# A change to a kernel

A Trainium2 kernel in Tile for eight cores. Each change is traced through the code before it is run; then its result is given, and at the end why.

## The inputs

From the reference program:

~~~python
D_MODEL = 1024
BATCH = 1
SEQ = 1024
DEPTH = 1
HEAD_DIM = 64
ROPE_THETA = 10000.0
NORM_EPS = 1e-6
NEG_INF = -1e30
BIG = 1e4
NSA_HEADS = 8
NSA_KV_HEADS = 2
NSA_GROUP = NSA_HEADS // NSA_KV_HEADS
CMP_BLOCK = 32
CMP_STRIDE = 16
CMP_HIDDEN = 256
SLC_BLOCK = 64
SLC_TOPN = 8
SLC_LOCAL = 2
WINDOW = 512
NSA_QCHUNK = 64
DSA_HEADS = 8
IDX_HEADS = 4
IDX_DIM = 64
DSA_TOPK_MAX = 256
DSA_QCHUNK = 128
D_FF = -(-8 * D_MODEL // (3 * 256)) * 256
IN_SPLIT = (
    NSA_HEADS * HEAD_DIM,
    NSA_KV_HEADS * HEAD_DIM,
    NSA_KV_HEADS * HEAD_DIM,
    NSA_KV_HEADS * HEAD_DIM,
    NSA_KV_HEADS * HEAD_DIM,
    NSA_KV_HEADS * HEAD_DIM,
    NSA_KV_HEADS * HEAD_DIM,
    3 * NSA_HEADS,
    DSA_HEADS * HEAD_DIM,
    HEAD_DIM,
    HEAD_DIM,
    IDX_HEADS * IDX_DIM,
    IDX_DIM,
    IDX_HEADS,
    2 * D_MODEL,
)
D_IN = sum(IN_SPLIT)
kernel_name = 'hybrid_nsa_dsa_gated_block'
_drawn_inputs = setup_float32
def setup_float32(seed: int = 0) -> dict:
    key = jax.random.key(0)
    ks = jax.random.split(key, 17)
    f32 = jnp.float32
    def w(k, shape, fan_in):
        return jax.random.normal(k, shape, f32) * fan_in ** -0.5
    def gain(k, shape):
        return 1.0 + 0.05 * jax.random.normal(k, shape, f32)
    return {
        'x': jax.random.normal(ks[0], (BATCH, SEQ, D_MODEL), f32),
        'norm_mix': gain(ks[1], (DEPTH, D_MODEL)),
        'w_in': w(ks[2], (DEPTH, D_MODEL, D_IN), D_MODEL),
        'cmp_pos_k': 0.1 * jax.random.normal(ks[3], (DEPTH, CMP_BLOCK, HEAD_DIM), f32),
        'cmp_w1_k': w(ks[4], (DEPTH, CMP_BLOCK * HEAD_DIM, CMP_HIDDEN), CMP_BLOCK * HEAD_DIM),
        'cmp_w2_k': w(ks[5], (DEPTH, CMP_HIDDEN, HEAD_DIM), CMP_HIDDEN),
        'cmp_pos_v': 0.1 * jax.random.normal(ks[6], (DEPTH, CMP_BLOCK, HEAD_DIM), f32),
        'cmp_w1_v': w(ks[7], (DEPTH, CMP_BLOCK * HEAD_DIM, CMP_HIDDEN), CMP_BLOCK * HEAD_DIM),
        'cmp_w2_v': w(ks[8], (DEPTH, CMP_HIDDEN, HEAD_DIM), CMP_HIDDEN),
        'w_branch_nsa': w(ks[9], (DEPTH, NSA_HEADS * HEAD_DIM, D_MODEL), NSA_HEADS * HEAD_DIM),
        'w_branch_dsa': w(ks[10], (DEPTH, DSA_HEADS * HEAD_DIM, D_MODEL), DSA_HEADS * HEAD_DIM),
        'w_out': w(ks[11], (DEPTH, D_MODEL, D_MODEL), D_MODEL),
        'norm_ffn': gain(ks[12], (DEPTH, D_MODEL)),
        'w_gate': w(ks[13], (DEPTH, D_MODEL, D_FF), D_MODEL),
        'w_up': w(ks[14], (DEPTH, D_MODEL, D_FF), D_MODEL),
        'w_down': w(ks[15], (DEPTH, D_FF, D_MODEL), D_FF),
        'norm_final': gain(ks[16], (D_MODEL,)),
    }
def setup_float32(seed=0):
    import zlib
    import numpy as np
    out = dict(_drawn_inputs(seed))
    spreads = {}
    factors = {'norm_mix': 3.323, 'cmp_pos_k': 8.0, 'cmp_pos_v': 3.856, 'norm_ffn': 3.703}
    for name, (base, spread) in spreads.items():
        noise = np.random.default_rng([zlib.crc32(name.encode()), seed]).standard_normal(out[name].shape)
        drawn = base * np.exp(spread * noise) if base else spread * noise
        out[name] = __import__('jax').numpy.asarray(drawn.astype(out[name].dtype))
    for name, factor in factors.items():
        out[name] = (out[name] * factor).astype(out[name].dtype)
    return out
def setup_inputs():
    return {k: jnp.asarray(v).astype(jnp.bfloat16) for k, v in setup_float32(0).items()}
~~~

## The kernel

This version passes the check below. Parts that the changes do not touch are left out, as marked.

~~~python
import ml_dtypes
import numpy as np
from concourse import bass, mybir
from concourse.libnrt import PhysicalAddress, get_dma_mask_from_physical
from concourse.replica_groups import logical_to_physical_core_id
F32 = mybir.dt.float32
F16 = mybir.dt.float16
BF = mybir.dt.bfloat16
U16 = mybir.dt.uint16
I32 = mybir.dt.int32
AF = mybir.ActivationFunctionType
OP = mybir.AluOpType
AX = mybir.AxisListType
NEG = -30000.0
S = 1024
TOPK = 256
def input_shard_spec():
    return {}
def _tables():
    half = 32
    inv = (10000.0 ** (-np.arange(half, dtype=np.float32) / half)).astype(np.float32)
    ang = np.arange(S, dtype=np.float32)[:, None] * inv[None, :]
# ... lines 23 to 35 left out
    add = np.where(~adm, -1e30, np.where(forced, 1e4, 0.0)).astype(np.float32)
    hmr = np.tile((np.arange(4)[None, :] == (np.arange(128) // 32)[:, None]).astype(np.float32), (8, 1))
    io8 = np.tile(np.arange(1, 9, dtype=np.float32)[None, :], (1024, 1))
# ... lines 39 to 54 left out
    for pp in range(128):
        e4[pp, pp // 32, :, pp % 32] = 1.0
    ident = np.eye(128, dtype=np.float16)
    par = np.zeros((128, 2, 64), np.float16)
    for pp in range(128):
        par[pp, pp % 2, pp // 2] = 1.0
    pick = np.zeros((128, 2, 2, 32), np.float16)
    for pp in range(128):
        h, i = pp // 32, pp % 32
        pick[pp, h % 2, h // 2, i] = 1.0
    c16 = np.concatenate([ident, e4.reshape(128, 512), par.reshape(128, 128), pick.reshape(128, 128)], axis=1)
    return cs, small.astype(np.float32), cneg, c16, kst.reshape(512, S), qst
def kernel(tc, ins, outs):
# ... lines 68 to 79 left out
    P_ = tc.tile_pool(name="persist", bufs=1)
    W_ = tc.tile_pool(name="wts", bufs=9)
    PS_ = tc.tile_pool(name="ps", bufs=1, space=bass.MemoryType.PSUM)
    AT = tc.tile_pool(name="att", bufs=1, side="right")
    with P_ as sb, W_ as wp, PS_ as ps:
        at = AT.__enter__()
        EP = tc.tile_pool(name="early", bufs=1)
# ... lines 87 to 90 left out
        def wload(view, shape, wp=wp, ahead=2):
            t = wp.tile([128, 4096], BF, name="w", tag="w")
            n = shape[0] * shape[1]
            v = t[:, 0:n].rearrange("p (k c) -> p k c", k=shape[0])
            hk = shape[0] // 2
            for a, b in ((0, hk), (hk, shape[0])) if n > 2048 else ((0, shape[0]),):
                d = sp.dma_start(out=v[:, a:b, :], in_=view[:, a:b, :])
                if len(wq) >= ahead:
                    tc.add_manual_dep(d.ins, wq[-ahead].ins.name, dep, reason="pace")
                wq.append(d)
            return v
        def big(name="big"):
            return ps.tile([128, 1024], F32, name=name, tag="big", bufs=2)
        def bank(name="st"):
            return ps.tile([128, 512], F32, name=name, tag="st", bufs=3)
        def trb(shape, dt=F16, name="tr"):
            return ps.tile(shape, dt, name=name, tag="st", bufs=3)
        def bc(ap, axis, shape):
            return ap.unsqueeze(axis).to_broadcast(shape)
        xk = tp.tile([128, 1024], BF, name="xk", tag="a1")
        xq = sb.tile([128, 1024], BF, name="xq")
        sp.dma_start(out=xk[:], in_=x[bass.ds(pid * 128, 128), :])
        gmix = tp.tile([128, 1024], BF, name="gmix", tag="a2")
# ... lines 114 to 116 left out
        c16 = sb.tile([128, 896], F16, name="c16")
        sp.dma_start(out=c16[:], in_=d_c16[:, :])
        csk = tp.tile([128, 96], F32, name="csk")
        small = sb.tile([128, 205], F32, name="small")
        cneg = at.tile([128, 1024], F16, name="cneg")
        r2 = at.tile([128, 8, 640], F16, name="r2")
        qall = at.tile([128, 6, 512], F16, name="qall")
        qtail = at.tile([128, 2, 256], F16, name="qtail")
        ident = c16[:, 0:128]
        E4 = c16[:, 128:640]
        par = c16[:, 640:768].rearrange("p (a b) -> p a b", a=2)
# ... lines 128 to 134 left out
        eps = sb.tile([128, 1], F32, name="eps")
        pool.memset(eps[:], 1e-6)
        warm0 = sb.tile([128, 1], F32, name="warm0")
        act.activation(out=warm0[:], in_=eps[:], func=AF.Sqrt)
        def wcols(a, b):
            return w_in.rearrange("(k p) c -> p k c", p=128)[:, :, a:b]
# ... lines 141 to 146 left out
        w2 = tp.tile([128, 2, 2, 64], BF, name="w2")
        post = tp.tile([128, 2, 16], BF, name="post")
# ... lines 149 to 159 left out
        for c in range(2):
            sp.dma_start(out=qtail[64:128, c, :], in_=d_qst[:, 512:768])
        wG = [wload(wcols(2268 + 512 * c, 2268 + 512 * (c + 1)), (8, 512)) for c in range(4)]
        wbr = [wload(ins[n][0].rearrange("(k p) c -> p k c", p=128), (4, 1024)) for n in ("w_branch_nsa", "w_branch_dsa")]
        wo_v = ins["w_out"][0].rearrange("(k p) c -> p k c", p=128)
        wo = [wload(wo_v[:, 4 * a:4 * a + 4, :], (4, 1024)) for a in range(2)]
        def rsqrt_(ss, tag, newton):
            y = tp.tile([128, 4], F32, name="rs_y", tag=tag + "y")
            act.activation(out=y[:, 0:1], in_=ss, func=AF.Sqrt, scale=1.0 / 1024, bias=eps[:, 0:1])
            dve.reciprocal(out=y[:, 1:2], in_=y[:, 0:1])
            if not newton:
                return y[:, 1:2]
            v = tp.tile([128, 1], F32, name="rs_v", tag=tag + "v")
            dve.tensor_scalar(out=v[:], in0=ss, scalar1=1.0 / 1024, scalar2=1e-6, op0=OP.mult, op1=OP.add)
            dve.scalar_tensor_tensor(out=y[:, 2:3], in0=y[:, 1:2], scalar=v[:, 0:1], in1=y[:, 1:2], op0=OP.mult, op1=OP.mult)
            dve.tensor_scalar(out=y[:, 2:3], in0=y[:, 2:3], scalar1=-0.5, scalar2=1.5, op0=OP.mult, op1=OP.add)
            dve.tensor_tensor(out=y[:, 3:4], in0=y[:, 2:3], in1=y[:, 1:2], op=OP.mult)
            return y[:, 3:4]
        def mm(out, terms, first=True, last=True):
            n = len(terms)
            for i, (l, r_) in enumerate(terms):
                pe.matmul(out, lhsT=l, rhs=r_, start=(first and i == 0), stop=(last and i == n - 1), skip_group_check=True)
        def rope(dst, z, cs, nh, eng=None, after=None):
            dve = eng or nc.vector
            t2 = tp.tile([128, 8, 64], F32, name="ropet", tag="xT1k" if eng else "ropet", bufs=1)
# ... lines 185 to 188 left out
            if after is not None:
                tc.add_manual_dep(i0.ins, after.ins.name, nosync, reason="order")
# ... lines 191 to 194 left out
        MS = tc.manual_schedule(engines={mybir.EngineType.PE, mybir.EngineType.Activation, mybir.EngineType.DVE})
        MS.__enter__()
        sums, gained, his, los = {}, {}, {}, {}
        T = {}
        def n_sum(tag, xsrc):
            junk = tp.tile([128, 1024], BF, name="junk", tag="junk")
            sums[tag] = tp.tile([128, 1], F32, name="ss", tag=tag + "ss")
            act.activation(out=junk[:], in_=xsrc, func=AF.Square, accum_out=sums[tag][:])
        def n_gain(tag, xsrc):
            gained[tag] = tp.tile([128, 1024], F32, name="xg", tag="rl", bufs=2)
            pool.tensor_tensor(out=gained[tag][:], in0=xsrc, in1=gmix[:], op=OP.mult)
        def n_hi(tag, r, xsrc):
            his[tag] = tp.tile([128, 1024], F16, name="hi", tag="xhi" + tag)
            dve.scalar_tensor_tensor(out=his[tag][:], in0=xsrc, scalar=r, in1=gmix[:], op0=OP.mult, op1=OP.mult)
        def n_lo(tag, r):
            los[tag] = tp.tile([128, 1024], F16, name="lo", tag="xlo" + tag)
            dve.scalar_tensor_tensor(out=los[tag][:], in0=gained[tag][:], scalar=r, in1=his[tag][:], op0=OP.mult, op1=OP.subtract)
        def n_T(src, a, tag, copy):
            pt = ps.tile([128, 8, 128], F16, name="xT", tag="st", bufs=3)
            for k in range(8):
                pe.transpose(out=pt[:, k, :], in_=src[:, 128 * k:128 * k + 128], identity=ident)
            d = (at if (a, tag) == (0, "q") else tp).tile([128, 8, 128], F16, name="xT%d%s" % (a, tag), tag="xT%d%s" % (a, tag))
            for k in (0, 4):
                copy(out=d[:, k:k + 4, :], in_=pt[:, k:k + 4, :])
            return d
        rk = tp.tile([128, 8, 64], F32, name="rk", tag="a3")
        sendi = tp.tile([128, 128], F16, name="sendi")
        send1 = tp.tile([128, 384], F16, name="send1")
        send2 = tp.tile([64, 5, 128], F16, name="send2")
        send3 = tp.tile([128, 5, 65], F16, name="send3")
        pool.memset(send3[:, :, 64:65], 1.0)
        ri = at.tile([128, 8, 128], F16, name="ri")
        r1 = tp.tile([128, 8, 384], F16, name="r1")
        r3 = at.tile([128, 8, 325], F16, name="r3")
        CC = tc.collective(replica_groups=[list(range(8))], shared_outs=[ri[:], r1[:], r2[0:64, :, :], r3[:]], sems=4)
# ... lines 230 to 242 left out
        zx = bank("zx")
        mm(zx[:, 0:64], [(kh[:, k, :], wI[:, k, 384:448]) for k in range(8)] + [(kl[:, k, :], wI[:, k, 384:448]) for k in range(8)])
        n_lo("q", rQ)
        qh = n_T(his["q"], 0, "q", act.copy)
        rope(rk[:, 0:1, :], zx[:, 0:64].rearrange("p (h d) -> p h d", d=64), csk[:], 1)
        ikp = tp.tile([128, 2, 64], F16, name="ikp")
        dve.tensor_copy(out=ikp[:, 0, :], in_=rk[:, 0, :])
        dve.tensor_tensor(out=ikp[:, 1, :], in0=rk[:, 0, :], in1=ikp[:, 0, :], op=OP.subtract)
        ql = n_T(los["q"], 1, "q", act.copy)
        ptk = trb([128, 128], name="ptk")
        pe.transpose(out=ptk[:], in_=ikp[:].rearrange("p a d -> p (a d)"), identity=ident)
        act.copy(out=sendi[:], in_=ptk[:])
        cc.remote_dma_broadcast_einops(ri[:], sendi[:], remote_sem=s0, repeat="R p f -> S p R f")
        zi = bank("zi")
        mm(zi[:, 0:256], [(qh[:, k, :], wI[:, k, 128:384]) for k in range(8)] + [(ql[:, k, :], wI[:, k, 128:384]) for k in range(8)])
        zg = trb([128, 32], F32, name="zg")
        mm(zg[:, 0:4], [(qh[:, k, :], wI[:, k, 448:452]) for k in range(8)] + [(ql[:, k, :], wI[:, k, 448:452]) for k in range(8)])
        zk = bank("zk")
        mm(zk[:, 0:256], [(kh[:, k, :], wK0[:, k, 0:256]) for k in range(8)], last=False)
        mm(zk[:, 0:128], [(kl[:, k, :], wK0[:, k, 0:128]) for k in range(8)], first=False)
        riq = tp.tile([128, 8, 64], F32, name="riq", tag="rq", bufs=2)
        rope(riq[:, 0:4, :], zi[:, 0:256].rearrange("p (h d) -> p h d", d=64), csq, 4)
        iq3 = tp.tile([128, 2, 4, 64], F16, name="iq3")
        dve.tensor_copy(out=iq3[:, 0, :, :], in_=riq[:, 0:4, :])
        dve.tensor_tensor(out=iq3[:, 1, :, :], in0=riq[:, 0:4, :], in1=iq3[:, 0, :, :], op=OP.subtract)
        iw = tp.tile([128, 4], F32, name="iw")
        dve.tensor_copy(out=iw[:], in_=zg[:, 0:4])
        iqT = tp.tile([128, 4, 128], F16, name="iqT")
        iqL = tp.tile([128, 4, 128], F16, name="iqL")
        for part, dst in ((0, iqT), (1, iqL)):
            pq = bank("pq")
            for h in range(4):
                for a in range(2):
                    pe.matmul(pq[64 * a:64 * a + 64, 128 * h:128 * h + 128], lhsT=iq3[:, part, h, :], rhs=ident, start=True, stop=True, skip_group_check=True)
            act.copy(out=dst[:].rearrange("p h t -> p (h t)"), in_=pq[:])
        z0 = zk[:, 0:256].rearrange("p (h d) -> p h d", d=64)
        kcp = tp.tile([128, 6, 64], F16, name="kcp")
        act.copy(out=kcp[:, 4:6, :], in_=z0[:, 2:4, :])
        zk2 = big("zk2")
        mm(zk2[:, 512:640], [(kh[:, k, :], wI[:, k, 0:128]) for k in range(8)])
        mm(zk2[:, 0:256], [(kh[:, k, :], wK0[:, k, 256:512]) for k in range(8)])
        rope(rk[:, 1:3, :], z0[:, 0:2, :], csk[:], 2)
        dve.tensor_copy(out=kcp[:, 0:2, :], in_=rk[:, 1:3, :])
        dve.tensor_tensor(out=kcp[:, 2:4, :], in0=rk[:, 1:3, :], in1=kcp[:, 0:2, :], op=OP.subtract)
        mm(zk2[:, 256:512], [(kh[:, k, :], wK1[:, k, 0:256]) for k in range(8)])
        ptc = trb([128, 6, 64], F32, name="ptc")
        for c in range(6):
            for a in range(2):
# ... lines 291 to 294 left out
        kz = tp.tile([128, 5, 64], F32, name="kz", tag="kz")
# ... lines 296 to 299 left out
        k16 = tp.tile([128, 5, 64], F16, name="k16")
# ... lines 301 to 303 left out
        score = at.tile([128, 1024], F32, name="score")
        def index_mm(h):
            pi = big("pi")
            for c in range(2):
                mm(pi[:, 512 * c:512 * c + 512], [(iqT[:, h, :], ikT[:, 4 * c:4 * c + 4, :]), (iqL[:, h, :], ikT[:, 4 * c:4 * c + 4, :])])
            rl = tp.tile([128, 1024], F32, name="rl", tag="rl", bufs=2)
            act.activation(out=rl[:], in_=pi[:], func=AF.Relu)
            if h == 0:
                dve.tensor_scalar(out=score[:], in0=rl[:], scalar1=iw[:, 0:1], scalar2=None, op0=OP.mult)
            else:
                dve.scalar_tensor_tensor(out=score[:], in0=rl[:], scalar=iw[:, h:h + 1], in1=score[:], op0=OP.mult, op1=OP.add)
# ... lines 315 to 319 left out
        index_mm(2)
        pkt = trb([64, 5, 128], name="pkt")
        for c in range(5):
            pe.transpose(out=pkt[:, c, :], in_=k16[:, c, :], identity=ident)
        act.copy(out=send2[:], in_=pkt[:])
        cc.remote_dma_broadcast_einops(r2[0:64, :, :], send2[:].rearrange("p c f -> p (c f)"), remote_sem=s2, repeat="R p f -> S p R f")
# ... lines 326 to 332 left out
        V = r3[:].rearrange("p r (c d) -> p r c d", c=5)
        ROUNDS = 12
        ra = at.tile([128, 1], F32, name="ra")
        sn = at.tile([128, 1024], F32, name="sn")
        s16 = at.tile([128, 1024], F16, name="s16")
        nb0 = at.tile([128, 1], F32, name="nb0")
        pool.memset(nb0[:], 0.0)
        pre0 = at.tile([128, 1], F32, name="pre0")
        pool.memset(pre0[:], -0.5)
        cnt0 = at.tile([128, 1], F32, name="cnt0")
        rs_ = {"u": nb0, "pre": pre0, "k": 0}
        def normalise_scores():
            dve.tensor_reduce(out=ra[:], in_=score[:], axis=AX.X, op=OP.max, apply_absolute_value=True)
            dve.tensor_scalar(out=ra[:], in0=ra[:], scalar1=1e-30, scalar2=None, op0=OP.max)
            dve.reciprocal(out=ra[:], in_=ra[:])
            dve.scalar_tensor_tensor(out=sn[:], in0=score[:], scalar=ra[:, 0:1], in1=cneg, op0=OP.mult, op1=OP.add)
        def rnd():
            k = rs_["k"]
            assert k < ROUNDS
            rs_["k"] = k + 1
            sj = at.tile([128, 1024], F16, name="sj", tag="sj")
            cnt = at.tile([128, 1], F32, name="cnt", tag="cnt", bufs=2) if k else cnt0
            act.activation(out=sj[:], in_=(s16 if k else sn)[:], func=AF.Sign, scale=2.0 ** max(k - 1, 0), bias=rs_["u"][:, 0:1], accum_out=cnt[:])
            u = at.tile([128, 1], F32, name="u", tag="u", bufs=2)
            pool.tensor_scalar(out=u[:], in0=cnt[:], scalar1=float(2 * TOPK - S), scalar2=rs_["pre"][:, 0:1], op0=OP.is_lt, op1=OP.add)
            pre = at.tile([128, 1], F32, name="pre", tag="pre", bufs=2)
            pool.tensor_scalar(out=pre[:], in0=u[:], scalar1=2.0, scalar2=-0.5, op0=OP.mult, op1=OP.add)
            rs_["u"], rs_["pre"] = u, pre
        zq_ = tp.tile([128, 1024], F16, name="zeq", tag="a1")
        zr = tp.tile([128, 1024], F16, name="zrank", tag="a2")
        n0 = at.tile([128, 1], F32, name="n0")
        def zeros_0():
            dve.tensor_scalar(out=zq_[:], in0=sn[:], scalar1=0.0, scalar2=None, op0=OP.is_equal)
        def zeros_a():
            dve.tensor_tensor_scan(out=zr[:], data0=zq_[:], data1=zq_[:], initial=1024.0, op0=OP.add, op1=OP.max)
        def zeros_w():
            dve.tensor_scalar(out=n0[:], in0=zr[:, 1023:1024], scalar1=cnt0[:, 0:1], scalar2=2.0, op0=OP.subtract, op1=OP.mult)
            dve.tensor_scalar(out=n0[:], in0=n0[:], scalar1=1024.0, scalar2=None, op0=OP.add)
            dve.scalar_tensor_tensor(out=zq_[:], in0=zr[:], scalar=-4.0, in1=zq_[:], op0=OP.mult, op1=OP.mult)
        def zeros_b():
            dve.scalar_tensor_tensor(out=sn[:], in0=zq_[:], scalar=n0[:, 0:1], in1=sn[:], op0=OP.add, op1=OP.min)
        KO = [0, 256, 768, 1536, 2560]
        KD = at.tile([128, 2560], F16, name="KD")
# ... lines 376 to 379 left out
        def topk():
            hi_ = at.tile([128, 1], F32, name="hi_")
            dve.tensor_scalar(out=hi_[:], in0=rs_["u"][:], scalar1=-2.0 ** (1 - ROUNDS), scalar2=2.0 ** -ROUNDS, op0=OP.mult, op1=OP.add)
            zk_ = at.tile([128, 1024], F16, name="zk_")
            need = at.tile([128, 1], F32, name="need")
            dve.tensor_scalar(out=zk_[:], in0=s16[:], scalar1=hi_[:, 0:1], scalar2=0.0, op0=OP.is_gt, op1=OP.add, accum_out=need[:])
            dve.scalar_tensor_tensor(out=score[:], in0=zk_[:], scalar=-8.0, in1=sn[:], op0=OP.mult, op1=OP.add)
            t8 = at.tile([128, 8], F32, name="t8")
# ... lines 388 to 391 left out
            o8 = at.tile([128, 8], F32, name="o8")
            th = at.tile([128, 1], F32, name="th")
# ... lines 394 to 399 left out
        qFh = tp.tile([64, 8, 128], F16, name="qFh")
        qFl = tp.tile([64, 8, 128], F16, name="qFl")
        qlo = tp.tile([128, 8, 64], F16, name="qlo")
        def q_mm(name, terms):
            zqs[name] = bank("zq" + name)
            mm(zqs[name][:], terms)
        def q_rope(name):
            rqs[name] = tp.tile([128, 8, 64], F32, name="rq", tag="rq", bufs=2)
            rope(rqs[name][:], zqs[name][:].rearrange("p (h d) -> p h d", d=64), csq, 8)
            q16s[name] = tp.tile([128, 8, 64], F16, name="q16", tag="q16", bufs=2)
            dve.tensor_copy(out=q16s[name][:], in_=rqs[name][:])
        def q_out_f32(name):
            hold["zs"] = zs = tp.tile([128, 8, 64], F32, name="zs", tag="xT0k")
            act.copy(out=zs[:].rearrange("p h d -> p (h d)"), in_=zqs[name][:])
        def q_rope_pool(name):
            rqs[name] = tp.tile([128, 8, 64], F32, name="rq", tag="rq", bufs=2)
            rope(rqs[name][:], hold["zs"][:], csq, 8, eng=pool)
            q16s[name] = tp.tile([128, 8, 64], F16, name="q16", tag="q16", bufs=2)
            pool.tensor_copy(out=q16s[name][:], in_=rqs[name][:])
        def q_all():
            for g in range(2):
                dve.tensor_copy(out=qall[0:64, g, :].rearrange("p (j h i) -> p h j i", j=4, h=4),
                                in_=qFh[:, 4 * g:4 * g + 4, :].rearrange("p h (j i) -> p h j i", j=4))
        def q_turn(src):
            pt = trb([64, 8, 128], name="pt")
            for h in range(8):
                pe.transpose(out=pt[:, h, :], in_=src[:, h, :], identity=ident)
            return pt
        def q_out(pt, c, g):
            act.copy(out=qall[0:64, c + g, :].rearrange("p (j h i) -> p h j i", j=4, h=4),
                     in_=pt[:, 4 * g:4 * g + 4, :].rearrange("p h (j i) -> p h j i", j=4))
        th_a = tp.tile([128, 24], F32, name="th_a")
        ga = tp.tile([128, 24], F16, name="ga")
        ga32 = tp.tile([128, 24], F32, name="ga32")
        gtmp = tp.tile([128, 24, 4], F32, name="gtmp")
        gsel = at.tile([128, 4, 3, 2], F32, name="gsel")
        zgs = []
        hold = {}
        def gate_0():
            zgs.append(trb([128, 24], F32, name="zga"))
            mm(zgs[0][:], [(qh[:, k, :], wK1[:, k, 256:280]) for k in range(8)])
        def gate_a():
            act.activation(out=th_a[:], in_=ga32[:], func=AF.Tanh, scale=0.5)
        def gate_a2():
            dve.tensor_scalar(out=ga[:], in0=th_a[:], scalar1=0.5, scalar2=0.5, op0=OP.mult, op1=OP.add)
        def gate_b():
            hold["pg"] = trb([128, 4, 24], F32, name="pg")
            for j in range(4):
                pe.matmul(hold["pg"][:, j, :], lhsT=E4[:, 128 * j:128 * j + 128], rhs=ga[:], start=True, stop=True, skip_group_check=True)
        def gate_out():
            dve.tensor_tensor(out=gtmp[:], in0=hold["pg"][:].rearrange("p j (a h) -> p (j a) h", h=4), in1=bc(hm, 1, [128, 24, 4]), op=OP.mult)
            dve.tensor_reduce(out=gsel[:].rearrange("p j b g -> p (j b g)"), in_=gtmp[:], axis=AX.X, op=OP.add)
        sg = sb.tile([128, 2048], F16, name="sg")
        pgms = {}
        def gm(c, half):
            if half == 0:
                pgms[c] = bank("pgm")
            mm(pgms[c][:], [(qh[:, k, :], wG[c][:, k, :]) for k in range(4 * half, 4 * half + 4)], first=half == 0, last=half == 1)
        def gm_out(c):
            act.activation(out=sg[:, 512 * c:512 * c + 512], in_=pgms[c][:], func=AF.Tanh, scale=0.5)
        phs, pbs, bias = {}, {}, {}
        gel = tp.tile([128, 4, 128], F32, name="gel", tag="a3")
        g16 = tp.tile([128, 4, 128], F16, name="g16")
        glo = tp.tile([128, 2, 128], F16, name="glo")
        def c_bias(a):
            pb = ps.tile([128, 4], F32, name="pb", tag="o", bufs=1)
            for hc in range(2):
                mm(pb[:, hc:hc + 1], [(w1[a][:, l, 128 * hc:128 * hc + 128], post[:, a, l:l + 1]) for l in range(16)])
            bias[a] = tp.tile([128, 2], F32, name="bias%d" % a)
            pbs[a] = pb
        def c_bias_out(a):
            dve.tensor_copy(out=bias[a][:], in_=pbs[a][:, 0:2])
        def c_mm(a, hc):
            if hc == 0:
                phs[a] = bank("ph")
            terms = [(l, c0) for l in range(16) for c0 in ((0, 2) if a == 0 else (4,))]
            for i, (l, c0) in enumerate(terms):
                o = phs[a][:, 256 * hc:256 * hc + 256].rearrange("p (g n) -> p g n", g=2)[:, :, (1 if l < 8 else 0):(65 if l < 8 else 64)]
                mv = r1[:].rearrange("p r (c m e) -> p c r m e", c=6, e=8)[:, c0:c0 + 2, :, :, l % 8]
                pe.matmul(o.rearrange("p g (r m) -> p g r m", r=8), lhsT=w1[a][:, l, 128 * hc:128 * hc + 128], rhs=mv,
                          start=(i == 0), stop=(i == len(terms) - 1), skip_group_check=True)
        def c_gelu(a):
            for hc in range(2):
                act.activation(out=gel[:, 2 * a + hc, 0:126].rearrange("p (g n) -> p g n", g=2),
                               in_=phs[a][:, 256 * hc:256 * hc + 256].rearrange("p (g n) -> p g n", g=2)[:, :, 1:64],
                               func=AF.Gelu_apprx_tanh, bias=bias[a][:, hc:hc + 1])
        def c_round(a):
            dve.tensor_copy(out=g16[:, 2 * a:2 * a + 2, 0:126], in_=gel[:, 2 * a:2 * a + 2, 0:126])
            if a == 0:
                dve.tensor_tensor(out=glo[:, :, 0:126], in0=gel[:, 0:2, 0:126], in1=g16[:, 0:2, 0:126], op=OP.subtract)
        kch = tp.tile([64, 2, 64], F16, name="kch")
        kcl = tp.tile([64, 2, 64], F16, name="kcl")
        pool.memset(kch[:], 0.0)
        pool.memset(kcl[:], 0.0)
        vcs = tp.tile([64, 2, 64], F16, name="vcs")
        def c_keys():
            hold["pkc"] = trb([64, 512], F32, name="pkc")
            mm(hold["pkc"][:, 0:126], [(w2[:, 0, hc, :], s_[:, hc, 0:126]) for hc in range(2) for s_ in (g16, glo)])
        def c_keys_out():
            pk_ = hold["pkc"][:, 0:126].rearrange("p (g n) -> p g n", g=2)
            dve.tensor_copy(out=kch[:, :, 0:63], in_=pk_)
            dve.tensor_tensor(out=kcl[:, :, 0:63], in0=pk_, in1=kch[:, :, 0:63], op=OP.subtract)
        def c_values():
            hold["pvc"] = trb([64, 128], F32, name="pvc")
            for g in range(2):
                mm(hold["pvc"][0:63, 64 * g:64 + 64 * g], [(g16[:, 2 + hc, 63 * g:63 * g + 63], w2[:, 1, hc, :]) for hc in range(2)])
        def c_values_out():
            act.copy(out=vcs[0:63, :, :], in_=hold["pvc"][0:63, :].rearrange("p (g d) -> p g d", g=2))
        sc = tp.tile([128, 8, 64], F32, name="sc", tag="xT0k")
        mxc = tp.tile([128, 8], F32, name="mxc")
        ec = tp.tile([128, 8, 64], F32, name="ec", tag="xT1k")
        zc = tp.tile([128, 8], F32, name="zc")
        pc16 = tp.tile([128, 8, 64], F16, name="pc16")
        pcs = tp.tile([128, 2, 64], F32, name="pcs")
        bs = tp.tile([128, 2, 16], F32, name="bs")
        selb = tp.tile([128, 2, 16], F32, name="selb")
        m8 = tp.tile([128, 2, 8], F32, name="m8")
        sadd = tp.tile([128, 2, 64], F16, name="sadd")
        pool.memset(sadd[:], 0.0)
        acc = at.tile([128, 2, 4, 64], F32, name="acc")
        pT = tp.tile([64, 2, 512], F16, name="pT", tag="xhik")
        pos = []
        def cmp_scores():
            hold["psc"] = psc = bank("psc")
            for h in range(8):
                g = h // 4
                mm(psc[:, 64 * h:64 * h + 64], [(qFh[:, h, :], kch[:, g, :]), (qFl[:, h, :], kch[:, g, :]), (qFh[:, h, :], kcl[:, g, :])])
        def cmp_mask():
            dve.tensor_tensor(out=sc[:], in0=hold["psc"][:].rearrange("p (h n) -> p h n", h=8), in1=bc(cmask, 1, [128, 8, 64]), op=OP.add)
        def cmp_max():
            dve.tensor_reduce(out=mxc[:], in_=sc[:], axis=AX.X, op=OP.max)
            dve.tensor_tensor(out=sc[:], in0=sc[:], in1=bc(mxc[:], 2, [128, 8, 64]), op=OP.subtract)
        def cmp_exp():
            act.activation(out=ec[:], in_=sc[:], func=AF.Exp, scale=0.125)
# ... lines 534 to 548 left out
        def slc_mm(g):
            hold["pse%d" % g] = bank("pse")
            pe.matmul(hold["pse%d" % g][64:128, :], lhsT=sadd[:, g, :], rhs=E4, start=True, stop=True, skip_group_check=True)
        def slc_out(g):
            act.copy(out=qall[64:96, 2 + g, :], in_=hold["pse%d" % g][64:96, :])
        def cmp_round():
            pool.tensor_copy(out=pc16[:], in_=ec[:])
        def cmp_turn():
            hold["ppt"] = trb([64, 8, 128], name="ppt")
            for h in range(8):
                pe.transpose(out=hold["ppt"][:, h, :], in_=pc16[:, h, :], identity=ident)
        def cmp_turn_out():
            for g in range(2):
                act.copy(out=pT[:, g, :].rearrange("p (j h i) -> p h j i", j=4, h=4),
                         in_=hold["ppt"][:, 4 * g:4 * g + 4, :].rearrange("p h (j i) -> p h j i", j=4))
        def cmp_pv():
            hold["po"] = po = bank("po")
            for g in range(2):
                for j in range(4):
                    pe.matmul(po[:, 64 * (4 * g + j):64 * (4 * g + j) + 64], lhsT=pT[0:63, g, 128 * j:128 * j + 128], rhs=vcs[0:63, g, :], start=True, stop=True, skip_group_check=True)
        def cmp_out():
            for g in range(2):
                hold["ct%d" % g] = t = at.tile([128, 4, 64], F16, name="ct", tag="ct", bufs=2)
                dve.tensor_tensor(out=t[:], in0=hold["po"][:, 256 * g:256 * g + 256].rearrange("p (j d) -> p j d", j=4),
                                  in1=bc(gsel[:, :, 0, g], 2, [128, 4, 64]), op=OP.mult)
        def cmp_add():
            for g in range(2):
                pool.tensor_tensor(out=acc[:, g, :, :], in0=acc[:, g, :, :], in1=hold["ct%d" % g][:], op=OP.add)
        zst = [at.tile([128, 4, 65], F16, name="zst%d" % a) for a in range(6)]
# ... lines 578 to 580 left out
        def keys(kind, kc, j, k0, k1, K):
            if kind == "dsa":
                return KD[0:K, KO[j] + k0:KO[j] + k1]
            return kT[0:K, kc, k0 // 128:k1 // 128, :]
        def pieces(kind, qi, j, k0, k1):
            c = slice(128 * j, 128 * j + 128)
            if kind == "dsa":
                return [(k0, k1, qall[:, qi, c], 128)]
# ... lines 589 to 599 left out
        def s_mm(b, j):
            kind, qi, kc, _ = BL[b]
            lo_k = max(0, 256 * (j - 2)) if kind == "win" else 0
            n = 256 * (j + 1) - lo_k
            t = hold["s", b, j] = (bank if j < 2 else big)("s%d" % j)
            for a in range(0, n, 512):
                for k0, k1, q, K in pieces(kind, qi, j, lo_k + a, lo_k + min(n, a + 512)):
                    pe.matmul(t[:, k0 - lo_k:k1 - lo_k], lhsT=q, rhs=keys(kind, kc, j, k0, k1, K), start=True, stop=True, skip_group_check=True)
        def s_max(b, j):
            n = 256 * (j + 1) - (max(0, 256 * (j - 2)) if BL[b][0] == "win" else 0)
            dve.tensor_reduce(out=zst[b][:, j, 64:65], in_=hold["s", b, j][:, 0:n], axis=AX.X, op=OP.max, negate=True)
        def r_mm(b):
            pr = hold["r", b] = trb([65, 512], F32, name="pr")
            for j in range(4):
                pe.matmul(pr[:, 128 * j:128 * j + 128], lhsT=zst[b][:, j, :], rhs=ident, start=True, stop=True, skip_group_check=True)
        def r_out(b):
            kind, qi, _, _ = BL[b]
            act.copy(out=qall[64:65, qi, :], in_=hold["r", b][64:65, :])
            if kind == "win":
                act.copy(out=qtail[64:65, qi, :], in_=hold["r", b][64:65, 256:512])
        def j_end(b, p):
            return min(4, p + 3) if BL[b][0] == "win" else 4
# ... lines 622 to 636 left out
                            m += 1
                        q = qall[0:96, qi, 128 * j:128 * (j + m - i)]
                    pe.matmul(s_[:, e, 128 * (j - p):128 * (j - p + m - i)], lhsT=keys(kind, kc, j, 128 * kt, 128 * kt + 128, K),
                              rhs=q, start=True, stop=True, skip_group_check=True)
                    i = m
        def t_exp(b, p):
            w = 128 * (j_end(b, p) - p)
            pt = hold["p", b, p] = at.tile([128, 2, 512], F16, name="pt", tag="pt", bufs=3)
            act.activation(out=pt[:, :, 0:w], in_=hold["t", b, p][:, :, 0:w], func=AF.Exp, scale=0.125)
        def t_pv(b, p):
            if p == 0:
                hold["o", b] = ps.tile([128, 4, 65], F32, name="o", tag="o", bufs=1)
            o_, pt = hold["o", b], hold["p", b, p]
            for e in range(2):
                for j in range(p, j_end(b, p)):
                    pe.matmul(o_[:, j, :], lhsT=pt[:, e, 128 * (j - p):128 * (j - p) + 128], rhs=V[:, 2 * p + e, BL[b][2], :],
                              start=(p == 0 and e == 0 and j == 0), stop=(p == 3 and e == 1), skip_group_check=True)
        def t_fin(b):
            rz = at.tile([128, 4], F32, name="rz", tag="rz", bufs=2)
            dve.reciprocal(out=rz[:], in_=hold["o", b][:, :, 64])
            BL[b][3](hold["o", b], rz)
        def fin_nsa(branch, g, last):
            def f(o_, rz):
                dve.tensor_tensor(out=rz[:], in0=rz[:], in1=gsel[:, :, branch, g], op=OP.mult)
                if not last:
                    dve.tensor_tensor(out=acc[:, g, :, :], in0=o_[:, :, 0:64], in1=bc(rz[:], 2, [128, 4, 64]), op=OP.mult)
                    return
                t = at.tile([128, 4, 64], F16, name="ft", tag="ft", bufs=2)
                dve.tensor_tensor(out=t[:], in0=o_[:, :, 0:64], in1=bc(rz[:], 2, [128, 4, 64]), op=OP.mult)
                hold["ft%d" % g] = t
            return f
        def oa_add(g):
            pool.tensor_tensor(out=oa[:, g, :, :], in0=acc[:, g, :, :], in1=hold["ft%d" % g][:], op=OP.add)
        def fin_dsa(g):
            def f(o_, rz):
                dve.tensor_tensor(out=ob[:, g, :, :], in0=o_[:, :, 0:64], in1=bc(rz[:], 2, [128, 4, 64]), op=OP.mult)
            return f
        def to_T(o, g):
            hold["poT"] = po_ = bank("poT")
            for j in range(4):
                for a in range(2):
                    pe.matmul(po_[64 * a:64 * a + 64, 0:256].rearrange("p (c t) -> p c t", c=2)[:, :, 32 * j:32 * j + 32],
                              lhsT=o[:, g, j, :], rhs=pick[:, a, :], start=True, stop=True, skip_group_check=True)
            return po_
        def to_T_out(po_, d, g):
            act.copy(out=d[:, 2 * g:2 * g + 2, :].rearrange("p c t -> p (c t)"), in_=po_[:, 0:256])
        def branch_nsa():
            hold["py"] = py = big("py")
            for c in range(2):
                mm(py[:, 512 * c:512 * c + 512], [(oaT[:, k, :], wbr[0][:, k, 512 * c:512 * c + 512]) for k in range(4)])
        def branch_nsa_out():
            dve.scalar_tensor_tensor(out=m1[:], in0=sg[:, 0:1024], scalar=1.0, in1=hold["py"][:], op0=OP.add, op1=OP.mult)
        BL = ([("win", g, 2 + g, fin_nsa(2, g, False)) for g in range(2)] + [("slc", 2 + g, g, fin_nsa(1, g, True)) for g in range(2)]
              + [("dsa", 4 + g, 4, fin_dsa(g)) for g in range(2)])
        pys, ph2, half = {}, {}, [slice(512 * c, 512 * c + 512) for c in range(2)]
        def py_mm(c, k):
            if k == 0:
                pys[c] = bank("py%d" % c)
            mm(pys[c][:], [(obT[:, k + e, :], wbr[1][:, k + e, half[c]]) for e in range(2)], first=k == 0, last=k == 2)
        def m2_a(c):
            dve.scalar_tensor_tensor(out=m2[:, half[c]], in0=sg[:, 1024 + 512 * c:1536 + 512 * c], scalar=1.0, in1=pys[c][:], op0=OP.add, op1=OP.mult)
        def m2_b(c):
            dve.tensor_tensor(out=m2[:, half[c]], in0=m2[:, half[c]], in1=m1[:, half[c]], op=OP.add)
        def turn(src, c, idn, dt):
            pt = hold["turn", c] = trb([128, 4, 128], dt=dt, name="ptT")
            for k in range(4):
                pe.transpose(out=pt[:, k, :], in_=src[:, 512 * c + 128 * k:512 * c + 128 * k + 128], identity=idn)
        def turn_sum(a, b, c):
            pt = hold["turn", c] = trb([128, 4, 128], dt=F32, name="ptS")
            for k in range(4):
                cs_ = slice(512 * c + 128 * k, 512 * c + 128 * k + 128)
                mm(pt[:, k, :], [(a[:, cs_], ident), (b[:, cs_], ident)])
        def turn_out(dst, c):
            (dve.tensor_copy if c else act.copy)(out=dst[:, 4 * c:4 * c + 4, :], in_=hold["turn", c][:])
        def out_mm(c, a):
            if a == 0:
                ph2[c] = bank("pho%d" % c)
            mm(ph2[c][:], [(mgT[:, k, :], wo[a][:, k % 4, half[c]]) for k in range(4 * a, 4 * a + 4)], first=a == 0, last=a == 1)
        def res(c):
            dve.scalar_tensor_tensor(out=hres[:, half[c]], in0=ph2[c][:], scalar=0.5, in1=xq[:, half[c]], op0=OP.mult, op1=OP.add)
        def res_gain(c):
            dve.tensor_tensor(out=hg[:, half[c]], in0=hres[:, half[c]], in1=gffn[:, half[c]], op=OP.mult)
        normalise_scores()
        rnd()
        gate_0()
        dve.tensor_copy(out=ga32[:], in_=zgs[0][:])
        act.copy(out=s16[:], in_=sn[:])
        q_mm("a", [(qh[:, k, :], wQa[:, k, :]) for k in range(8)] + [(ql[:, k, :], wQa[:, k, :]) for k in range(8)])
        q_rope("a")
        q_mm("b", [(qh[:, k, :], wQb[:, k, :]) for k in range(8)])
        zeros_0()
        c_mm(0, 0)
        pta = q_turn(q16s["a"])
        dve.tensor_copy(out=qFh[:], in_=pta[:])
        rnd()
        q_all()
        c_bias(0)
        c_mm(0, 1)
        rnd()
        q_out_f32("b")
        pool.tensor_tensor(out=qlo[:], in0=rqs["a"][:], in1=q16s["a"][:], op=OP.subtract)
        c_bias_out(0)
        rnd()
        c_gelu(0)
        pool.tensor_copy(out=qtail[0:64, :, :], in_=qall[0:64, 0:2, 256:512])
        pool.tensor_copy(out=qall[0:64, 2:4, :], in_=qall[0:64, 0:2, :])
        s_mm(0, 0)
        s_mm(0, 1)
        zeros_a()
        s_mm(0, 2)
        s_max(0, 1)
        s_max(0, 2)
        rnd()
        c_round(0)
        s_mm(1, 3)
        ptl = q_turn(qlo)
        dve.tensor_copy(out=qFl[:], in_=ptl[:])
        gate_a()
        s_max(0, 0)
        rnd()
# ... lines 757 to 796 left out
        t_exp(0, 3)
        pt = q_turn(q16s["b"])
        q_out(pt, 4, 0)
        q_out(pt, 4, 1)
        t_mm(1, 1)
        t_mm(1, 0)
# ... lines 803 to 891 left out
        W2_ = tc.tile_pool(name="wts2", bufs=6, reuse_waits="tile")
        w2p = W2_.__enter__()
        LP = tc.tile_pool(name="late", bufs=1, reuse_waits="tile")
        tp = LP.__enter__()
        oa = tp.tile([128, 2, 4, 64], F16, name="oa")
        ob = tp.tile([128, 2, 4, 64], F16, name="ob")
        m1 = tp.tile([128, 1024], F16, name="m1")
# ... lines 899 to 901 left out
        gffn = tp.tile([128, 1024], BF, name="gffn")
        pool.dma_start(out=gffn[:], in_=ins["norm_ffn"][0:1, :].to_broadcast([128, 1024]))
        gfin = tp.tile([128, 1024], BF, name="gfin")
# ... lines 905 to 909 left out
        for a in range(6):
            nk = 4 if a < 5 else 2
            ffw.append((wd_v[:, 4 * a:4 * a + nk, :], (nk, 1024)))
        ffw = [wload(v, sh, wp=w2p if 3 <= i < 9 else wp, ahead=3 if i >= 3 else 2) for i, (v, sh) in enumerate(ffw)]
        oaT = tp.tile([128, 4, 128], F16, name="oaT")
        obT = tp.tile([128, 4, 128], F16, name="obT")
        m2 = tp.tile([128, 1024], F16, name="m2")
        mgT = tp.tile([128, 8, 128], F16, name="mgT")
# ... lines 918 to 932 left out
        t_pv(3, 0)
        t_pv(3, 1)
        t_mm(4, 0)
        oa_add(0)
        t_exp(3, 3)
        s_mm(5, 0)
        t_pv(3, 2)
        s_max(5, 0)
        t_pv(3, 3)
        t_mm(4, 3)
        s_max(5, 1)
        t_mm(4, 1)
        t_exp(4, 0)
        pa0 = to_T(oa, 0)
        t_exp(4, 3)
        r_mm(5)
        t_fin(3)
        t_exp(4, 1)
        r_out(5)
        t_mm(4, 2)
        oa_add(1)
        t_pv(4, 0)
        to_T_out(pa0, oaT, 0)
        t_pv(4, 1)
        t_exp(4, 2)
        t_mm(5, 1)
        t_mm(5, 0)
        t_exp(5, 1)
        t_pv(4, 2)
        t_exp(5, 0)
        t_pv(4, 3)
        t_mm(5, 3)
        pa1 = to_T(oa, 1)
        t_mm(5, 2)
        t_fin(4)
        t_exp(5, 2)
        t_pv(5, 0)
        t_pv(5, 1)
        t_exp(5, 3)
        t_pv(5, 2)
        pb0 = to_T(ob, 0)
        to_T_out(pa1, oaT, 1)
        t_pv(5, 3)
        branch_nsa()
        t_fin(5)
        pb1 = to_T(ob, 1)
        to_T_out(pb0, obT, 0)
        branch_nsa_out()
        py_mm(0, 0)
        to_T_out(pb1, obT, 1)
        py_mm(0, 2)
        py_mm(1, 0)
        py_mm(1, 2)
        m2_a(0)
        m2_a(1)
        AT.__exit__(None, None, None)
        L2 = tc.tile_pool(name="late2", bufs=1, side="right", reuse_waits="tile")
        l2 = L2.__enter__()
        hres = l2.tile([128, 1024], F32, name="hres")
        hg = tp.tile([128, 1024], BF, name="hg")
        hT = tp.tile([128, 8, 128], BF, name="hT")
        identb = sb.tile([128, 128], BF, name="identb")
        pool.tensor_copy(out=identb[:], in_=ident)
        junk2 = l2.tile([128, 1024], BF, name="junk2")
        ss2 = l2.tile([128, 2], F32, name="ss2")
        ssh = l2.tile([128, 1], F32, name="ssh")
        turn_sum(m2, m1, 0)
        turn_out(mgT, 0)
        turn_sum(m2, m1, 1)
        turn_out(mgT, 1)
        out_mm(0, 0)
        out_mm(0, 1)
        out_mm(1, 0)
        res(0)
        res_gain(0)
        for k in range(4, 8):
            if k == 6:
                turn(hg, 0, identb[:], BF)
                dve.tensor_copy(out=hT[:, 0:4, :], in_=hold["turn", 0][:])
            mm(ph2[1][:], [(mgT[:, k, :], wo[1][:, k % 4, half[1]])], first=False, last=k == 7)
        res(1)
        res_gain(1)
        pf0 = big("pf")
        up_ = lambda e, a, b: mm(pf0[:, 512 * e:512 * e + 512], [(hT[:, k, :], ffw[e][:, k, :]) for k in range(a, b)], first=a == 0, last=b == 8)
        up_(0, 0, 4)
        up_(1, 0, 2)
        turn(hg, 1, identb[:], BF)
        turn_out(hT, 1)
        up_(1, 2, 4)
        up_(0, 4, 8)
        up_(1, 4, 8)
        for c in range(2):
            act.activation(out=junk2[:, half[c]], in_=hres[:, half[c]], func=AF.Square, accum_out=ss2[:, c:c + 1])
        dve.tensor_tensor(out=ssh[:], in0=ss2[:, 0:1], in1=ss2[:, 1:2], op=OP.add)
        MS.__exit__(None, None, None)
        rh = rsqrt_(ssh[:], "ffn", False)
        tp = l2
        ones32 = tp.tile([128, 128], F32, name="ones32")
        pool.memset(ones32[:], 1.0)
        dg = tp.tile([128, 128], F32, name="dg")
        dve.tensor_scalar(out=dg[:], in0=ident, scalar1=rh, scalar2=None, op0=OP.mult)
        rhB = tp.tile([128, 128], F32, name="rhB")
        OC = ((0, 256), (256, 640), (640, 1024))
        every = [tp.tile([128, 8, hi - lo], BF, name="every%d" % c) for c, (lo, hi) in enumerate(OC)]
        snd = tp.tile([128, 1024], BF, name="snd")
        snds = [snd[:, lo:hi] for lo, hi in OC]
        OCC = tc.collective(replica_groups=[list(range(8))], shared_outs=[e[:] for e in every], sems=len(OC))
        oc = OCC.__enter__()
        ffa = tp.tile([128, 2816], F16, name="ffa")
        aT = tp.tile([128, 22, 128], F16, name="aT")
        DC = ((0, 512), (512, 832), (832, 1024))
        dn = lambda c, a, b: [(aT[:, k, :], ffw[12 + k // 4][:, k % 4, DC[c][0]:DC[c][1]]) for k in range(a, b)]
        for c in range(6):
            n = 512 if c < 5 else 256
            wg, wu = ffw[2 * c], ffw[2 * c + 1]
            if c:
                nf = n // 128
                pf = big("pf")
                for e, w in enumerate((wg, wu)):
                    for f in range(nf):
                        mm(pf[:, 512 * e + 128 * f:512 * e + 128 * f + 128], [(w[:, k, 128 * f:128 * f + 128], hT[:, k, :]) for k in range(8)])
                rb = bc(rhB[:], 1, [128, nf, 128])
                fv = lambda t: t.rearrange("p (f r) -> p f r", f=nf)
                gs = tp.tile([128, 512], F32, name="gs", tag="gs", bufs=2)
                sl = tp.tile([128, 512], F32, name="sl", tag="sl", bufs=2)
# ... lines 1058 to 1061 left out
                if c == 5:
                    pd0 = bank("pd0")
                    mm(pd0[:], dn(0, 0, 20), last=False)
                continue
            pf = pf0
            sl = tp.tile([128, 512], F32, name="sl", tag="sl", bufs=2)
            act.activation(out=sl[:, 0:n], in_=pf[:, 0:n], func=AF.Silu, scale=rh)
            dve.scalar_tensor_tensor(out=ffa[:, 512 * c:512 * c + n], in0=pf[:, 512:512 + n], scalar=rh, in1=sl[:, 0:n], op0=OP.mult, op1=OP.mult)
            pt = trb([128, 4, 128], name="paT")
            for k in range(n // 128):
                pe.transpose(out=pt[:, k, :], in_=ffa[:, 512 * c + 128 * k:512 * c + 128 * k + 128], identity=ident)
            dve.tensor_copy(out=aT[:, 4 * c:4 * c + n // 128, :], in_=pt[:, 0:n // 128, :])
            prB = bank("prB")[:, 0:128]
            mm(prB, [(ones32[:], dg[:])])
            act.copy(out=rhB[:], in_=prB)
        warm = tp.tile([128, 1], F32, name="warm")
        act.activation(out=warm[:], in_=sl[:, 0:1], func=AF.Square)
        act.activation(out=warm[:], in_=warm[:], func=AF.Sqrt)
        ss3 = tp.tile([128, 8], F32, name="ss3")
        hgf = tp.tile([128, 832], F32, name="hgf")
        for c, (lo, hi) in enumerate(DC):
            cs_ = slice(lo, hi)
            pd = (bank("pd%d" % c) if c else pd0)[:, 0:hi - lo]
            mm(pd, dn(c, 0 if c else 20, 22), first=c > 0)
            dve.tensor_tensor(out=hres[:, cs_], in0=pd, in1=hres[:, cs_], op=OP.add)
            dve_or_pool = pool if c == 0 else dve
            if c < 2:
                dve_or_pool.tensor_tensor(out=hgf[:, cs_], in0=hres[:, cs_], in1=gfin[:, cs_], op=OP.mult)
                act.activation(out=junk2[:, cs_], in_=hres[:, cs_], func=AF.Square, accum_out=ss3[:, c:c + 1])
                dve.tensor_scalar(out=ss3[:, 3 + c:4 + c], in0=ss3[:, c:c + 1], scalar1=1.0 / 1024, scalar2=ss3[:, 3:4] if c else 1e-6, op0=OP.mult, op1=OP.add)
            else:
                dve.scalar_tensor_tensor(out=junk2[:, cs_], in0=hres[:, cs_], scalar=1.0, in1=hres[:, cs_], op0=OP.mult, op1=OP.mult, accum_out=ss3[:, 2:3])
        act.activation(out=ss3[:, 5:6], in_=ss3[:, 2:3], func=AF.Sqrt, scale=1.0 / 1024, bias=ss3[:, 4:5])
        dve.reciprocal(out=ss3[:, 6:7], in_=ss3[:, 5:6])
# ... lines 1096 to 1122 left out
    def __enter__(self):
        return self
    def __exit__(self, *a):
        return False
~~~

## The check

Each version is built for the chip and then run in the instruction-level simulator with its race detector on. The run must end, and the outputs must be finite and agree with the reference within bounds. A version can fail by a data race, a semaphore race, a deadlock, NaN or inf, wrong values, a read of memory that it has not written, or a refusal by the build. The simulator fills memory that was never written with NaN and refuses most reads of bytes that still belong to an earlier tile. Tile gives a tile its slot at its first write; tiles of one tag take their slots in the order in which the code first writes them, while other ready work may be reordered; a deadlock over slots is found when the kernel is built. The race detector takes semaphore waits and drains, with what follows from them, as order. Queue order serves between TensorE's matmuls and transposes, except in the row-tile case below; on another engine it does not order a compute instruction's write after an earlier compute instruction's read, whatever the distance. It also counts as data races, when nothing orders them, two engines on one PSUM bank and 32-partition quadrant, reads included; two matmuls from different row tiles of one tiling mode into one bank and quadrant; and two Pool instructions in which different Q7 cores both read or both write the same 16 partitions, the cores being counted from each operand's start partition. A wait on an engine's compute instruction covers its earlier compute instructions. Most reads of SBUF or PSUM bytes last written under another tensor's name are refused, padding included.

## Change 1, to the kernel above

~~~diff
--- before.py
+++ after.py
@@ -451,10 +451,13 @@
             dve.tensor_reduce(out=gsel[:].rearrange("p j b g -> p (j b g)"), in_=gtmp[:], axis=AX.X, op=OP.add)
         sg = sb.tile([128, 2048], F16, name="sg")
         pgms = {}
+        def mmT(out, w, xT, nk, fs, col):
+            for f in fs:
+                mm(out[:, 128 * f:128 * f + 128], [(w[:, k, col + 128 * f:col + 128 * f + 128], xT[:, k, :]) for k in range(nk)])
         def gm(c, half):
             if half == 0:
                 pgms[c] = bank("pgm")
-            mm(pgms[c][:], [(qh[:, k, :], wG[c][:, k, :]) for k in range(4 * half, 4 * half + 4)], first=half == 0, last=half == 1)
+            mmT(pgms[c], wG[c], qh, 8, range(2 * half, 2 * half + 2), 0)
         def gm_out(c):
             act.activation(out=sg[:, 512 * c:512 * c + 512], in_=pgms[c][:], func=AF.Tanh, scale=0.5)
         phs, pbs, bias = {}, {}, {}
@@ -682,8 +685,7 @@
             act.copy(out=d[:, 2 * g:2 * g + 2, :].rearrange("p c t -> p (c t)"), in_=po_[:, 0:256])
         def branch_nsa():
             hold["py"] = py = big("py")
-            for c in range(2):
-                mm(py[:, 512 * c:512 * c + 512], [(oaT[:, k, :], wbr[0][:, k, 512 * c:512 * c + 512]) for k in range(4)])
+            mmT(py, wbr[0], oaT, 4, range(8), 0)
         def branch_nsa_out():
             dve.scalar_tensor_tensor(out=m1[:], in0=sg[:, 0:1024], scalar=1.0, in1=hold["py"][:], op0=OP.add, op1=OP.mult)
         BL = ([("win", g, 2 + g, fin_nsa(2, g, False)) for g in range(2)] + [("slc", 2 + g, g, fin_nsa(1, g, True)) for g in range(2)]
@@ -692,20 +694,15 @@
         def py_mm(c, k):
             if k == 0:
                 pys[c] = bank("py%d" % c)
-            mm(pys[c][:], [(obT[:, k + e, :], wbr[1][:, k + e, half[c]]) for e in range(2)], first=k == 0, last=k == 2)
+            mmT(pys[c], wbr[1], obT, 4, range(k, k + 2), 512 * c)
         def m2_a(c):
             dve.scalar_tensor_tensor(out=m2[:, half[c]], in0=sg[:, 1024 + 512 * c:1536 + 512 * c], scalar=1.0, in1=pys[c][:], op0=OP.add, op1=OP.mult)
         def m2_b(c):
-            dve.tensor_tensor(out=m2[:, half[c]], in0=m2[:, half[c]], in1=m1[:, half[c]], op=OP.add)
+            dve.tensor_tensor(out=mgT[:].rearrange("p k r -> p (k r)")[:, half[c]], in0=m2[:, half[c]], in1=m1[:, half[c]], op=OP.add)
         def turn(src, c, idn, dt):
             pt = hold["turn", c] = trb([128, 4, 128], dt=dt, name="ptT")
             for k in range(4):
                 pe.transpose(out=pt[:, k, :], in_=src[:, 512 * c + 128 * k:512 * c + 128 * k + 128], identity=idn)
-        def turn_sum(a, b, c):
-            pt = hold["turn", c] = trb([128, 4, 128], dt=F32, name="ptS")
-            for k in range(4):
-                cs_ = slice(512 * c + 128 * k, 512 * c + 128 * k + 128)
-                mm(pt[:, k, :], [(a[:, cs_], ident), (b[:, cs_], ident)])
         def turn_out(dst, c):
             (dve.tensor_copy if c else act.copy)(out=dst[:, 4 * c:4 * c + 4, :], in_=hold["turn", c][:])
         def out_mm(c, a):
@@ -978,12 +975,13 @@
         pb1 = to_T(ob, 1)
         to_T_out(pb0, obT, 0)
         branch_nsa_out()
+        to_T_out(pb1, obT, 1)
         py_mm(0, 0)
-        to_T_out(pb1, obT, 1)
         py_mm(0, 2)
         py_mm(1, 0)
         py_mm(1, 2)
         m2_a(0)
+        m2_b(0)
         m2_a(1)
         AT.__exit__(None, None, None)
         L2 = tc.tile_pool(name="late2", bufs=1, side="right", reuse_waits="tile")
@@ -996,10 +994,7 @@
         junk2 = l2.tile([128, 1024], BF, name="junk2")
         ss2 = l2.tile([128, 2], F32, name="ss2")
         ssh = l2.tile([128, 1], F32, name="ssh")
-        turn_sum(m2, m1, 0)
-        turn_out(mgT, 0)
-        turn_sum(m2, m1, 1)
-        turn_out(mgT, 1)
+        m2_b(1)
         out_mm(0, 0)
         out_mm(0, 1)
         out_mm(1, 0)
~~~

### Trace

1. Hunks in order.
 - `mmT` is new. For each block `f` it calls `mm` on `out[:, 128f:128f+128]` with `w[:, k, col+128f...]` as `lhsT` and `xT[:, k, :]` as `rhs`.
 - `gm` calls `mmT` on `pgms[c]` (tag "st"), `wG[c]` and `qh`, two blocks per half, 8 k.
 - `branch_nsa` calls `mmT` on `py` (tag "big"), `wbr[0]` and `oaT`, 8 blocks, 4 k.
 - `py_mm` calls `mmT` on `pys[c]` (tag "st"), `wbr[1]` and `obT`, blocks `k, k+1`, col `512 * c`.
 - `m2_b` now writes `mgT` flattened, instead of `m2`. `turn_sum` is deleted.
 - `to_T_out(pb1, obT, 1)` moves ahead of `py_mm(0, 0)`. `m2_b(0)` is added between `m2_a(0)` and `m2_a(1)`.
 - Two `turn_sum`/`turn_out` pairs go, and `m2_b(1)` takes their place.

2. Layout of the gate. By the Trainium skill's TensorE page a matmul gives `lhsT.T @ rhs`. The old `gm` had `qh` as `lhsT`, so rows were partitions. The new one has `wG[c][:, k, 128f:128f+128]` (128 contraction by 128 features) as `lhsT` and `qh[:, k, :]` (128 by 128 rows) as `rhs`. Hence `pgms[c][p, 128f+r]` is feature 512c+128f+p of row r. `gm(c, 0)` covers f = 0, 1 and `gm(c, 1)` covers f = 2, 3. Each sums all 8 k, so every column of the 512 is complete after the second call. `gm_out` copies elementwise into `sg[:, 512c:...]`, so `sg` is feature-major: block index 4c+f, column r.

3. Does everything that meets `sg` share that layout? `branch_nsa_out` multiplies `sg[:, 0:1024]` with `py`. In `py`, f = 0..7 writes columns 128f with `wbr[0][:, k, 128f:128f+128]` and `oaT[:, k, :]`, k = 0..3. `oaT` is [128, 4, 128], features by rows. Thus `py[p, 128f+r]` is feature 128f+p of row r. The gate block for columns 128f is 4c+f' with the same number, so `m1` matches elementwise. Row order: `to_T` places rows at `32 * j`, columns t of `oaT`, the same t that was the partition of the old `py` and paired with row p of the old `sg`. Now t is the column in both. They agree.

4. `py_mm`. The argument k used to choose contraction pieces; is the contraction still complete? `py_mm(0, 0)`: blocks 0, 1, with nk = 4, so all four `obT` slices. `py_mm(0, 2)`: blocks 2, 3. `py_mm(1, 0)`: weight columns 512+0 and 512+128, output columns 0 and 128 of `pys[1]`. `py_mm(1, 2)`: weight columns 768 and 896, ending at 1024, the width of `wbr[1]`. No column is skipped or repeated. `m2_a(c)` uses `sg[:, 1024+512c:...]`, which is gate piece 2+c, feature-major. Consistent.

5. The new reads in `py_mm(0, 0)`: it now reads `obT[:, 2:4, :]` at once. Who writes them first? `to_T_out(pb1, obT, 1)` writes `d[:, 2:4, :]`, and the diff places it before `py_mm(0, 0)`. Its source `pb1` comes from PE work earlier still, after `t_fin(5)`. The read has its writer ahead of it in code, so Tile draws the dependency.

6. `mm` flags. Each block starts with `start=True` in a bank that holds earlier finished blocks. The PSUM page says `first_mm` clears bits of the whole bank and quadrants but not data. Do any two groups stay open together? In `mmT` the k loop is innermost, so block f ends before block f+1 starts; between `gm` halves nothing is left partial either. Earlier sums are never accumulated again, so the cleared bits cost nothing. `py` spans two banks; blocks 0..3 and 4..7 fall wholly within one each (4 × 128 × 4 B = 2 KiB).

7. Operands. `lhsT` is BF weights and `rhs` is F16. `c_mm` already runs `w1[a]` as `lhsT` with F16 `r1`, and the old `gm` mixed the two types the other way round. M = 128 and N = 128 are within limits. `out` is a tile, sliced inside `mmT`, which is how `pys[c][:]` and `phs[a][:, ...]` are used.

8. `m2_b`: DVE adds `m2[:, half[c]]` and `m1[:, half[c]]`, both F16 SBUF from partition 0, into `mgT` columns 512c..512c+511, i.e. k = 4c..4c+3. The old `mgT[p, k, r]` was `turn_sum`'s product with `ident`: feature 128k+p, row r. The new value is the same element without the turn. The old path summed two F16 values in fp32 PSUM and rounded to F16; the new one adds in the DVE's fp32 and rounds to F16. `out_mm` still takes `mgT[:, k, :]` as `lhsT` and yields row-major `ph2`, fit for `res(c)` with `xq`.

9. Write before read for `mgT`: `out_mm(0, 0)` reads k = 0..3, written by `m2_b(0)`; `out_mm(0, 1)` reads k = 4..7, written by `m2_b(1)`, both printed earlier. `m2_a(1)` comes before `m2_b(1)`. `mgT` belongs to the "late" pool, so `AT.__exit__` does not touch it; its first write moves before that exit but after "late" is entered.

10. Slots of "st" (3 bufs). Old tail: pa1, sT of `t_mm(5, 2)`, pb0, pb1, py0, py1, ptS, ptS, pho0, pho1, ptT, ptT. New: pa1, sT of `t_mm(5, 2)`, pb0, pb1, py0, py1, pho0, pho1, ptT, ptT.
 - py0 takes pa1's slot, freed by `to_T_out(pa1...)`; py1 takes pb0's, freed by `to_T_out(pb0...)`.
 - pho0 takes pb1's slot, freed by `to_T_out(pb1...)`. pho1 takes py0's, freed by `m2_a(0)`.
 - The first ptT takes py1's slot, freed by `m2_a(1)`. The second takes pho0's, freed by `res(0)`.
 
 Each releasing instruction stands earlier in its engine's order and waits only on earlier PE work. No cycle. The waits of the removed ACT and DVE copies vanish with the PSUM tiles they served.

11. Does the earlier read of the second half of `wG[c]` in `gm(c, 0)` stall for ever? `wload` issues both halves into one tile, so one slot wait covers both; the pace edge points to an earlier DMA. The second half does not depend on `gm`'s own first half. No cycle arises. The calls to `gm` and `gm_out`, and any other use of `sg` or `turn_sum`, lie partly in omitted lines; the verdict does not rest on them.

12. Bank conflicts: `branch_nsa_out` reads "big" banks while PE fills "st" banks. ACT reads pb1's bank before pho0 reuses it, with a release between. All matmuls use the full 128 rows, so no two row tiles meet.

13. Weighing: no fault followed from the printed lines. The riskiest new access is `py_mm(0, 0)` reading `obT[:, 2:4, :]`, closed by the moved `to_T_out(pb1, obT, 1)`; next is the feature-major pairing of `sg`, closed by the matching block numbering in step 3. The forecast is that the version passes.

Verdict before the run: it passes the check (chance of passing: 88 in 100).

### Result

The version passed the check.

## Why change 1 passed

A near version read memory that it had not written, or went out of bounds:

~~~text
concourse.bass_interp.WorkerFailure: Worker process crashed during simulation: 1 (exit code 1), 2 (exit code 1), 3 (exit code 1), 4 (exit code 1), 5 (exit code 1), 6 (exit code 1), 7 (exit code 1), 8 (exit code 1)
Worker 1 raised RuntimeError: Attempt to read data for sbuf tensor obT_1533 (id: 225) accessed memory that's potentially conflicting with
- gtmp_549 (line 434, id: 95)
- g16_553 (line 465, id: 99)
~~~

From that version to this one:

~~~diff
--- before.py
+++ after.py
@@ -976,6 +976,6 @@
         to_T_out(pb0, obT, 0)
         branch_nsa_out()
+        to_T_out(pb1, obT, 1)
         py_mm(0, 0)
-        to_T_out(pb1, obT, 1)
         py_mm(0, 2)
         py_mm(1, 0)
~~~

The fragile place is the new `py_mm`. Before the change, `py_mm(0, 0)` took `obT[:, k + e, :]` for `e` in `range(2)`, that is slices 0 and 1. Now `mmT(pys[c], wbr[1], obT, 4, range(k, k + 2), 512 * c)` sums all four slices for each block, so the first call already reads `obT[:, 2:4, :]`. Those slices come only from `to_T_out(pb1, obT, 1)`, whose copy writes `d[:, 2 * g:2 * g + 2, :]` with `g` = 1. The passing version has that call ahead of `py_mm(0, 0)`, so Tile has a write on which to make the read wait.

The near version differs only in having it after. There the matmul's read has no earlier write of slices 2 and 3 to wait for, and the copy becomes a later write. The message fits: a read of `obT` meets bytes potentially conflicting with `gtmp` and `g16`, two earlier tiles. It names the tensor, not the instruction; the first block of `py_mm(0, 0)` is likely. The deciding rule comes from the check's description: most reads of bytes that still belong to an earlier tile are refused, this matmul's read of `obT` among them. In the old kernel the late copy was harmless, because slices 2 and 3 were first read by `py_mm(0, 2)`.

The trace in hindsight. Step 5 decided it: it found the widened read of `obT[:, 2:4, :]` and the moved `to_T_out(pb1, obT, 1)` that closes it, which the near run confirms. Step 12 is false as worded: "All matmuls use the full 128 rows"; `cmp_scores` contracts 64 rows of `qFh` and `cmp_pv` 63 of `pT`. The changed matmuls do use 128. Step 2 says that `gm_out` copies; it applies `AF.Tanh`, elementwise, so the layout stands. The slot walk of step 10 recounts correctly over three buffers, but its releasing instructions do not wait only on PE work: `m2_a(0)` and `m2_a(1)` also read `sg`, which ACT writes in `gm_out`. Step 7 took the dtype of `w1` from lines left out. The pass settles the layout pairing of steps 2 to 4, the slots and the left-out calls of `gm` for this check, not for the chip.

To carry over. When a matmul is turned so that its loop runs over output blocks instead of contraction pieces, check that every slice of the contraction operand is written before the first call, since that call now reads all of them.
